# A change to a kernel

A Trainium2 kernel in Tile for eight cores. Each change is traced through the code before it is run; then its result is given, and at the end why.

## The inputs

From the reference program:

~~~python
D_MODEL = 1024
BATCH = 1
SEQ = 512
DEPTH = 1
GRID_W = 64
NA_HEADS = 8
NA_HEAD_DIM = 64
NA_WIDTH = NA_HEADS * NA_HEAD_DIM
NA_WIN_ROWS = 8
NA_WIN_COLS = 16
DIFF_HEADS = 4
DIFF_HEAD_DIM = 64
DIFF_V_DIM = 2 * DIFF_HEAD_DIM
DIFF_QK = DIFF_HEADS * 2 * DIFF_HEAD_DIM
DIFF_WIDTH = DIFF_HEADS * DIFF_V_DIM
MIX_WIDTH = NA_WIDTH + DIFF_WIDTH
IN_WIDTH = 3 * NA_WIDTH + 2 * DIFF_QK + DIFF_WIDTH
IN_SPLITS = (NA_WIDTH, 2 * NA_WIDTH, 3 * NA_WIDTH, 3 * NA_WIDTH + DIFF_QK, 3 * NA_WIDTH + 2 * DIFF_QK)
ATTN_BLOCK = 128
T5_BUCKETS = 32
T5_MAX_DIST = 128
PEER_HEADS = 8
PEER_NKEYS = 128
PEER_N = PEER_NKEYS * PEER_NKEYS
PEER_DKEY = 256
PEER_TOPK = 16
PEER_CHUNK = 128
LN_EPS = 1e-5
DN_ALPHA = (2.0 * DEPTH) ** 0.25
DN_BETA = (8.0 * DEPTH) ** -0.25
NEG_BIG = -1e30
kernel_name = "hybrid_natten_diffattn_peer_encoder"
_drawn_inputs = setup_float32
def setup_float32(seed: int = 0) -> dict:
    key = jax.random.key(0)
    ks = jax.random.split(key, 24)
    nrm = jax.random.normal
    f32 = jnp.float32
    d = D_MODEL
    return {
        "x": nrm(ks[0], (BATCH, SEQ, d), f32),
        "c": nrm(ks[1], (BATCH, d), f32),
        "w_ada": nrm(ks[2], (DEPTH, d, 6 * d), f32) * (0.2 * d ** -0.5),
        "b_ada": nrm(ks[3], (DEPTH, 6 * d), f32) * 0.01,
        "w_in": nrm(ks[4], (DEPTH, d, IN_WIDTH), f32) * d ** -0.5,
        "w_out": nrm(ks[5], (DEPTH, MIX_WIDTH, d), f32) * (MIX_WIDTH ** -0.5 * DN_BETA),
        "na_rpb": nrm(ks[6], (DEPTH, NA_HEADS, 2 * NA_WIN_ROWS - 1, 2 * NA_WIN_COLS - 1), f32) * 0.1,
        "t5_bias": nrm(ks[7], (T5_BUCKETS, DIFF_HEADS), f32) * 0.1,
        "lambda_q1": nrm(ks[8], (DEPTH, DIFF_HEAD_DIM), f32) * 0.1,
        "lambda_k1": nrm(ks[9], (DEPTH, DIFF_HEAD_DIM), f32) * 0.1,
        "lambda_q2": nrm(ks[10], (DEPTH, DIFF_HEAD_DIM), f32) * 0.1,
        "lambda_k2": nrm(ks[11], (DEPTH, DIFF_HEAD_DIM), f32) * 0.1,
        "diff_subln": 1.0 + 0.02 * nrm(ks[12], (DEPTH, DIFF_V_DIM), f32),
        "ln1_g": 1.0 + 0.02 * nrm(ks[13], (DEPTH, d), f32),
        "ln1_b": 0.02 * nrm(ks[14], (DEPTH, d), f32),
        "w_query": nrm(ks[15], (DEPTH, d, PEER_HEADS * PEER_DKEY), f32) * d ** -0.5,
        "sub_keys": nrm(ks[16], (DEPTH, 2, PEER_NKEYS, PEER_DKEY // 2), f32) * (PEER_DKEY // 2) ** -0.5,
        "expert_down": nrm(ks[17], (DEPTH, PEER_N, d), f32) * d ** -0.5,
        "expert_up": nrm(ks[18], (DEPTH, PEER_N, d), f32) * DN_BETA,
        "ln2_g": 1.0 + 0.02 * nrm(ks[19], (DEPTH, d), f32),
        "ln2_b": 0.02 * nrm(ks[20], (DEPTH, d), f32),
    }
def setup_float32(seed=0):
    import zlib
    import numpy as np
    out = dict(_drawn_inputs(seed))
    spreads = {}
    factors = {'na_rpb': 2.71,
     'lambda_k1': 4.971,
     'lambda_q2': 5.427,
     'diff_subln': 2.797,
     'ln2_g': 2.835,
     'ln2_b': 2.949}
    for name, (base, spread) in spreads.items():
        noise = np.random.default_rng([zlib.crc32(name.encode()), seed]).standard_normal(out[name].shape)
        drawn = base * np.exp(spread * noise) if base else spread * noise
        out[name] = __import__('jax').numpy.asarray(drawn.astype(out[name].dtype))
    for name, factor in factors.items():
        out[name] = (out[name] * factor).astype(out[name].dtype)
    return out
def setup_inputs():
    return {k: jnp.asarray(v).astype(jnp.bfloat16) for k, v in setup_float32(0).items()}
~~~

## The kernel

This version passes the check below. Parts that the changes do not touch are left out, as marked.

~~~python
import math
import numpy as np
import ml_dtypes
from concourse import mybir
import concourse.bass as bass
BF = mybir.dt.bfloat16
F32 = mybir.dt.float32
I32 = mybir.dt.int32
AF = mybir.ActivationFunctionType
ALU = mybir.AluOpType
AX = mybir.AxisListType
GROUPS = [list(range(8))]
DN_ALPHA = 2.0 ** 0.25
LAMBDA_INIT = 0.8 - 0.6 * math.exp(0.0)
LN_EPS = 1e-5
NEG = -1e30
CAND = [(0, 1, 16), (1, 1, 8), (2, 2, 5), (4, 4, 3), (8, 8, 1)]
NCAND = sum(n * w for _, n, w in CAND)
def input_shard_spec():
    sh = ("core_a", "core_b", "hbm")
    return {
        "w_ada": (None, None, sh),
        "b_ada": (None, sh),
        "expert_down": (None, sh, None),
        "expert_up": (None, sh, None),
    }
def _t5_onehot():
    rel = np.arange(1024) - 511
    n = np.abs(rel)
    large = 8 + sum((n >= b).astype(int) for b in (12, 16, 23, 32, 46, 64, 91))
    bucket = np.where(rel > 0, 16, 0) + np.where(n < 8, n, large)
    return (np.arange(32)[:, None] == bucket[None, :]).astype(ml_dtypes.bfloat16)
def _const_bf():
    ident = np.eye(128)
    c = np.arange(64)
    start = np.clip(c - 8, 0, 48)
    valid = (c[None, :] >= start[:, None]) & (c[None, :] < start[:, None] + 16)
    mask = np.where(valid, 0.0, NEG)
    mask = np.concatenate([mask[::-1], mask[::-1]], 0)
# ... lines 40 to 47 stand in the diff
    comb16 = 0.125 * ((p[:, None] % 16) == (p[None, :] % 16))
    f = np.concatenate([np.eye(128), comb, comb16], 1).astype(np.float32).view(np.int32)
    rev = np.broadcast_to(127 - np.arange(128), (128, 128))
    code = []
    for a0, n, w in CAND:
        for a in range(a0, a0 + n):
            for b in range(w):
                code.append(255 - (16 * a + b))
    code = np.broadcast_to(np.array(code), (128, NCAND))
    return np.concatenate([f, rev, code], 1).astype(np.int32)
def kernel(tc, ins, outs):
    nc = tc.nc
    pid = nc.partition_id()
    head = pid // 2
    V, S, G, T = nc.vector, nc.scalar, nc.gpsimd, nc.tensor
    ET = mybir.EngineType
    d_bf = nc.inline_tensor(_const_bf(), name="k_cbf")
    d_i32 = nc.inline_tensor(_const_i32(), name="k_ci32")
    d_t5 = nc.inline_tensor(_t5_onehot(), name="k_t5")
    tab = np.zeros((8, 2), np.float32)
    for r in range(8):
        tab[r] = (1.0, 0.0) if r % 2 == 0 else (0.0, -1.0)
    d_tab = nc.inline_tensor(tab, name="k_tab")
    s_rpb = nc.dram_tensor("s_rpb", [16, 128], BF, kind="Internal")
    s_t5 = nc.dram_tensor("s_t5", [1, 1024], BF, kind="Internal")
    s_x1 = nc.dram_tensor("s_x1", [64, 1024], F32, kind="Internal")
    s_mod = nc.dram_tensor("s_mod", [48, 128], F32, kind="Internal")
    def after(later, earlier):
        tc.add_manual_dep(later.ins if hasattr(later, "ins") else later,
                          (earlier.ins if hasattr(earlier, "ins") else earlier).name,
# ... lines 78 to 84 stand in the diff
        def psB(dtype=F32, shape=(128, 512)):
            return PS.tile(list(shape), dtype, name="psB", tag="B", bufs=2)
        def at(kb, shape, dtype, name):
            return BIG.tile(shape, dtype, name=name, offset=int(kb * KB))
        x_sb = at(0, [128, 4, 1024], BF, "x_sb")
        xn = at(8, [128, 4, 1024], BF, "xn")
        hT = at(16, [128, 8, 512], BF, "hT")
        wa = at(24, [128, 8, 768], BF, "wa")
        win = at(36, [128, 8, 448], BF, "win")
        wout = at(68, [128, 8, 1024], BF, "wout")
        wq = at(84, [128, 8, 2048], BF, "wq")
        dnT = at(116, [128, 8, 2048], BF, "dnT")
        every = at(148, [128, 8, 8, 64], BF, "every")
# ... lines 98 to 110 stand in the diff
        c_sb = P.tile([128, 8], BF, name="c_sb")
        brow = P.tile([1, 768], BF, name="brow")
        pad = P.tile([16, 128], BF, name="pad")
# ... lines 114 to 137 stand in the diff
            win_dma.append(nc.sync.dma_start(out=win[:, :, 64 * j:64 * j + 64],
# ... lines 139 to 150 stand in the diff
            V.reciprocal(ex[:], ex[:])
            V.tensor_mul(ex[:], ex[:], c_sb[:])
            sc = P.tile([128, 8, 2], BF, name="sc")
            V.tensor_copy(sc[:, :, 0], ex[:])
            V.tensor_sub(sc[:, :, 1], ex[:], sc[:, :, 0])
            one2 = P.tile([1, 2], BF, name="one2")
            V.memset(one2[:], 0.0)
            V.memset(one2[:, 0:1], 1.0)
            mps = psA(shape=(128, 6, 2))
            for k in range(8):
                for m in range(6):
# ... lines 162 to 175 stand in the diff
            for n in range(4):
                for h in range(2):
                    V.bn_stats(st[:, n, h, :], x_sb[:, n, 512 * h:512 * h + 512])
# ... lines 179 to 184 stand in the diff
            for d2 in range(4):
                pt = psA(BF, (128, 2, 512))
                pts.append(pt)
                for e in range(2):
                    dt = 2 * d2 + e
                    for n in range(4):
                        T.transpose(pt[:, e, 128 * n:128 * n + 128], xn[:, n, 128 * dt:128 * dt + 128], ident)
# ... lines 192 to 208 stand in the diff
                    o = 64 * (6 - 2 * qt)
                    return BBf[:, o:o + 512]
# ... lines 211 to 219 stand in the diff
            ls = P.tile([128, 2], F32, name="ls")
            V.reduce_sum(ls[:], lp[:], axis=AX.X)
            le = P.tile([128, 2], F32, name="le")
            S.activation(le[:], ls[:], AF.Exp)
            lam = P.tile([128, 1], F32, name="lam")
            V.tensor_sub(lam[:], le[:, 0:1], le[:, 1:2])
            V.tensor_scalar_add(lam[:], lam[:], LAMBDA_INIT)
            fac = P.tile([128, 1], F32, name="fac")
            V.scalar_tensor_tensor(fac[:], lam[:], tabs[:, 1:2], tabs[:, 0:1], ALU.mult, ALU.add)
            ednv = ins["expert_down"][0].rearrange("(i p) d -> p i d", p=128)
            wov = ins["w_out"][0].rearrange("(k p) e -> p k e", p=128)
            wqv = ins["w_query"][0].rearrange("(k p) e -> p k e", p=128)
            bulk = list(win_dma)
            def load(out, in_, gate=None):
                i = nc.sync.dma_start(out=out, in_=in_)
                after(i, bulk[-2])
                if gate is not None:
                    after(i, gate)
# ... lines 238 to 266 stand in the diff
            for j in range(2):
                pp = psA()
                for dt in range(8):
                    T.matmul(pp[:], win[:, dt, 128 * j:128 * j + 128], hT[:, dt, :], start=(dt == 0), stop=(dt == 7))
                if j == 0:
# ... lines 272 to 283 stand in the diff
            oN = at(171, [128, 4, 64], BF, "oN")
            oD = at(160, [128, 4, 128], F32, "oD")
            tiles = [(1, qt) for qt in range(4)] + [(0, qt) for qt in range(4)]
            pst, ptt = {}, {}
            def att_s(t):
                m, qt = tiles[t]
                sl = slice(64 * m, 64 * m + 64)
                pp = psA()
# ... lines 292 to 308 stand in the diff
                w = 128 if m else 64
                v = vD if m else vN
                po = psA(shape=(128, w))
                for kt in range(4):
                    T.matmul(po[:], ptt[t][:, kt, :], v[:, kt, :], start=(kt == 0), stop=(kt == 3))
                if m:
# ... lines 315 to 323 stand in the diff
                    att_o(t - 2)
                if t == 5:
# ... lines 326 to 348 stand in the diff
                pt = psA(BF, (128, 4, 64))
# ... lines 350 to 372 stand in the diff
                V.bn_stats(st_[:], y)
                V.bn_aggr(mv_[:], st_[:])
                V.scalar_tensor_tensor(mv_[:, 1:2], mv_[:, 0:1], mv_[:, 0:1], mv_[:, 1:2], ALU.mult, ALU.add)
                pc = psA(shape=(128, 2))
                T.matmul(pc[:], cmat, mv_[:], start=True, stop=True)
                cm = P.tile([128, 2], F32, name="cm" + tg)
                V.tensor_copy(cm[:], pc[:])
                rs = P.tile([128, 1], F32, name="rs" + tg)
                V.scalar_tensor_tensor(rs[:], cm[:, 0:1], cm[:, 0:1], cm[:, 1:2], ALU.mult, ALU.subtract)
                V.tensor_scalar(rs[:], rs[:], -1.0, LN_EPS, ALU.mult, ALU.add)
                G.tensor_tensor(rs[:], rs[:], half_t[:, 0:1], ALU.pow)
                return cm, rs
            y1 = at(162, [128, 512], F32, "y1")
            V.tensor_tensor(y1[:], py[:], gate_a[:], ALU.mult)
            V.scalar_tensor_tensor(y1[:], xo[:], DN_ALPHA, y1[:], ALU.mult, ALU.add)
            cm, rs = ln_stats(y1[:], "1", comb)
            V.scalar_tensor_tensor(y1[:], y1[:], cm[:, 0:1], rows["ln1_g"][:], ALU.subtract, ALU.mult)
            x1 = P.tile([128, 512], F32, name="x1")
            V.scalar_tensor_tensor(x1[:], y1[:], rs[:], rows["ln1_b"][:], ALU.mult, ALU.add)
            cm, rs = ln_stats(x1[:], "2", comb)
            xn1 = at(164, [128, 512], F32, "xn1")
            V.tensor_scalar(xn1[:], x1[:], cm[:, 0:1], rs[:], ALU.subtract, ALU.mult)
            pt = psA(shape=(128, 4, 128))
            for b in range(4):
                T.transpose(pt[:, b, :], xn1[:, 128 * b:128 * b + 128], identf)
            h32 = at(160, [128, 8, 64], F32, "h32")
            hv = h32[:].rearrange("p (f b) t -> p b f t", f=2)
            ptv = pt[:].rearrange("p b (f t) -> p b f t", f=2)
            def modb(ap):
                return ap.rearrange("p (f b) -> p b f", f=2).unsqueeze(3).broadcast_to([128, 4, 2, 64])
            V.tensor_tensor(hv, ptv, modb(modp1[:, 32:40]), ALU.mult)
            V.tensor_tensor(hv, hv, modb(mod[:, 24:32]), ALU.add)
            hhi = P.tile([128, 8, 64], BF, name="hhi")
            hlo = P.tile([128, 8, 64], BF, name="hlo")
            V.tensor_copy(hhi[:], h32[:])
# ... lines 408 to 428 stand in the diff
            i = nc.sync.dma_start(out=up[:, 2 * g:2 * g + 2, :], in_=eupv[:, 2 * g:2 * g + 2, :])
            after(i, bulk[-2])
            bulk.append(i)
            up_dma.append(i)
        x1r = P.tile([128, 4, 128], F32, name="x1r")
        for hf in range(2):
            nc.sync.dma_start(out=s_x1[:, 512 * hf:512 * hf + 512], in_=x1[64 * hf:64 * hf + 64, :])
        for q in range(4):
            nc.sync.dma_start(out=x1r[:, q, :], in_=bass.AP(s_x1, 16 * 1024 * q, [[128, 8], [1024, 16], [1, 128]]))
        for nm_ in ("ln2_g", "ln2_b"):
            rows[nm_] = P.tile([128, 128], BF, name="row_" + nm_)
            nc.sync.dma_start(out=rows[nm_][:], in_=bass.AP(ins[nm_].tensor if hasattr(ins[nm_], "tensor") else ins[nm_], 0, [[128, 8], [0, 16], [1, 128]]))
        recvP = [at(116 + 2 * q, [128, 1024], BF, f"recvP{q}") for q in range(4)]
        fin = [at(124 + 2 * q, [128, 1024], BF, f"fin{q}") for q in range(4)]
        with tc.collective(replica_groups=GROUPS, shared_outs=[Gr[0][:], Gr[1][:]], sems=2) as cc:
            qhi = at(80, [128, 16, 64], BF, "qhi")
            qlo = at(82, [128, 16, 64], BF, "qlo")
            sp = at(64, [128, 8, 128], I32, "sp")
            spf = sp[:].bitcast(F32)
            for g in range(2):
                pq = psB(shape=(128, 8, 64))
                for h8 in range(8):
                    hp = 8 * g + h8
                    for dt in range(8):
                        w = wq[:, dt, 128 * hp:128 * hp + 128]
                        mi = T.matmul(pq[:, h8, :], w, hhi[:, dt, :], start=(dt == 0), stop=False)
                        T.matmul(pq[:, h8, :], w, hlo[:, dt, :], start=False, stop=(dt == 7))
                if g == 0:
                    after(up_dma[0], mi)
                S.copy(qhi[:, 8 * g:8 * g + 8, :], pq[:])
                V.tensor_tensor(qlo[:, 8 * g:8 * g + 8, :], pq[:], qhi[:, 8 * g:8 * g + 8, :], ALU.subtract)
            for g in range(2):
                pS = psA(shape=(128, 4, 128))
                for hq2 in range(2):
                    for p_ in range(2):
                        for par in range(2):
                            hp = ((2 * g + hq2) * 2 + par) * 2 + p_
                            o = pS[64 * par:64 * par + 64, hq2 * 2 + p_, :]
                            T.matmul(o, qhi[:, hp, :], keysT[:, p_, :], start=True, stop=False)
                            T.matmul(o, qlo[:, hp, :], keysT[:, p_, :], start=False, stop=True)
                V.scalar_tensor_tensor(sp[:, 4 * g:4 * g + 4, :], pS[:].bitcast(I32), -128,
                                       rev.unsqueeze(1).broadcast_to([128, 4, 128]),
# ... lines 471 to 480 left out
            V.tensor_copy(idf[:], idi[:].rearrange("p (h q) k -> p h q k", q=2))
            tv = tops[:].rearrange("p (h q) k -> p h q k", q=2)
            cand = P.tile([128, 4, NCAND], F32, name="cand")
            pos = 0
            for a0, n, w in CAND:
                o = cand[:, :, pos:pos + n * w].rearrange("p h (a b) -> p h a b", a=n)
                V.tensor_tensor(o, tv[:, :, 0, a0:a0 + n].unsqueeze(3).broadcast_to([128, 4, n, w]),
                                tv[:, :, 1, 0:w].unsqueeze(2).broadcast_to([128, 4, n, w]), ALU.add)
                pos += n * w
            cci = cand[:].bitcast(I32)
            V.scalar_tensor_tensor(cci, cci, -256, code.unsqueeze(1).broadcast_to([128, 4, NCAND]),
                                   ALU.bitwise_and, ALU.bitwise_or)
            best = P.tile([128, 4, 16], F32, name="best")
            for j in range(4):
                V.max(best[:, j, 0:8], cand[:, j, :])
                V.match_replace(cand[:, j, :], best[:, j, 0:8], cand[:, j, :], -3.0e38)
                V.max(best[:, j, 8:16], cand[:, j, :])
            cdi = P.tile([128, 2, 64], I32, name="cdi")
            bi = best[:].bitcast(I32).rearrange("p h k -> p (h k)")
            V.tensor_scalar(cdi[:, 0, :], bi, 255, 255, ALU.bitwise_and, ALU.bitwise_xor)
            V.tensor_scalar(cdi[:, 1, :], cdi[:, 0, :], 15, None, ALU.bitwise_and)
            V.tensor_scalar(cdi[:, 0, :], cdi[:, 0, :], 4, None, ALU.logical_shift_right)
            cdf = P.tile([128, 2, 64], BF, name="cdf")
            V.tensor_copy(cdf[:], cdi[:])
            ge = P.tile([128, 4, 16], F32, name="ge")
            V.tensor_tensor(ge[:], best[:], best[:, :, 0:1].broadcast_to([128, 4, 16]), ALU.subtract)
            S.activation(ge[:], ge[:], AF.Exp)
            gs = P.tile([128, 4], F32, name="gs")
            V.reduce_sum(gs[:], ge[:], axis=AX.X)
            V.reciprocal(gs[:], gs[:])
            ijg = P.tile([128, 3, 64], BF, name="ijg")
            V.tensor_tensor(ijg[:, 2, :].rearrange("p (h k) -> p h k", h=4), ge[:],
                            gs[:].unsqueeze(2).broadcast_to([128, 4, 16]), ALU.mult)
            eq = at(68, [128, 64, 16], BF, "eq")
            with nc.allow_low_precision(reason="integers up to 127 with one non-zero term per sum"):
                for s_ in range(2):
                    V.tensor_tensor(eq[:], cdf[:, s_, :].unsqueeze(2).broadcast_to([128, 64, 16]),
                                    i16.unsqueeze(1).broadcast_to([128, 64, 16]), ALU.is_equal)
# ... lines 519 to 525 stand in the diff
                    sl = slice(64 * par, 64 * par + 64)
# ... lines 527 to 589 stand in the diff
                             start=(g == 0), stop=(g == 7))
# ... lines 591 to 596 stand in the diff
                V.scalar_tensor_tensor(of[:], y2[:], rs[:], rows["ln2_b"][:], ALU.mult, ALU.add)
# ... lines 598 to 608 stand in the diff
~~~

## The check

Each version is built for the chip and then run in the instruction-level simulator with its race detector on. The run must end, and the outputs must be finite and agree with the reference within bounds. A version can fail by a data race, a semaphore race, a deadlock, NaN or inf, wrong values, a read of memory that it has not written, or a refusal by the build. The simulator fills memory that was never written with NaN and refuses most reads of bytes that still belong to an earlier tile. Tile gives a tile its slot at its first write; tiles of one tag take their slots in the order in which the code first writes them, while other ready work may be reordered; a deadlock over slots is found when the kernel is built.

## Change 1, to the kernel above

~~~diff
--- before.py
+++ after.py
@@ -40,8 +40,7 @@
     z = np.zeros((128, 240))
     z[np.arange(128), 112 + np.arange(128) % 16] = 1.0
     i16 = np.broadcast_to(np.arange(16.0), (128, 16))
-    io = np.broadcast_to(np.arange(128.0), (128, 128))
-    return np.concatenate([ident, ident[::-1], mask, z, i16, io], 1).astype(ml_dtypes.bfloat16)
+    return np.concatenate([ident, ident[::-1], mask, z, i16], 1).astype(ml_dtypes.bfloat16)
 def _const_i32():
     p = np.arange(128)
     comb = 0.5 * ((p[:, None] % 64) == (p[None, :] % 64))
@@ -78,7 +77,7 @@
                           mybir.DependencyInfo(mybir.DependencyClass.Sync, mybir.DependencyReason.DATA),
                           reason="order of the loads")
     with tc.sbuf_pool(name="big", bufs=1) as BIG, tc.sbuf_pool(name="sm", bufs=1) as P, \
-            tc.psum_pool(name="ps", bufs=1) as PS, tc.manual_schedule(engines={ET.SP}):
+            tc.psum_pool(name="ps", bufs=1) as PS, tc.manual_schedule(engines={ET.SP, ET.DVE, ET.Pool}):
         KB = 1024
         def psA(dtype=F32, shape=(128, 512)):
             return PS.tile(list(shape), dtype, name="psA", tag="A", bufs=6)
@@ -98,13 +97,14 @@
         up = at(0, [128, 16, 1024], BF, "up")
         act = at(40, [128, 16, 512], BF, "act")
         Gr = [at(56, [128, 8, 512], BF, "Gr0"), at(72, [128, 8, 512], BF, "Gr1")]
-        oA = [at(84, [128, 32, 128], BF, "oA0"), at(92, [128, 32, 128], BF, "oA1")]
-        oB = [at(100, [128, 32, 128], BF, "oB0"), at(108, [128, 32, 128], BF, "oB1")]
+        iota = at(32, [128, 128, 32], BF, "iota")
+        oA = [at(84, [128, 128, 32], BF, "oA0"), at(92, [128, 128, 32], BF, "oA1")]
+        oB = [at(100, [128, 128, 32], BF, "oB0"), at(108, [128, 128, 32], BF, "oB1")]
         Gs = [at(156, [128, 8, 16, 32], BF, "Gs0"), at(164, [128, 8, 16, 32], BF, "Gs1")]
         modall = P.tile([128, 8, 6], F32, name="modall")
         recvN = at(170, [64, 8, 64], BF, "recvN")
         recvD = at(166, [64, 8, 128], F32, "recvD")
-        cbf = P.tile([128, 704], BF, name="cbf")
+        cbf = P.tile([128, 576], BF, name="cbf")
         NCI = 512 + NCAND
         ci = P.tile([128, NCI], I32, name="ci")
         onehot = at(64, [32, 1024], BF, "onehot")
@@ -114,24 +114,24 @@
         t5c = P.tile([32, 1], BF, name="t5c")
         half_t = P.tile([128, 8], F32, name="half_t")
         ident, flip, mask = cbf[:, 0:128], cbf[:, 128:256], cbf[:, 256:320]
-        zsel, i16, iota = cbf[:, 320:560], cbf[:, 560:576], cbf[:, 576:704]
+        zsel, i16 = cbf[:, 320:560], cbf[:, 560:576]
         identf = ci[:, 0:128].bitcast(F32)
         comb = ci[:, 128:256].bitcast(F32)
         comb16 = ci[:, 256:384].bitcast(F32)
         rev, code = ci[:, 384:512], ci[:, 512:]
         nc.sync.dma_start(out=c_sb[:], in_=ins["c"][0].rearrange("(p k) -> p k", k=8))
-        nc.scalar.dma_start(out=cbf[:], in_=d_bf[:, :])
         G.memset(pad[:], 0.0)
         nc.gpsimd.dma_start(out=pad[0:15, 48:79], in_=ins["na_rpb"][0].rearrange("h r c -> r h c")[:, bass.ds(pid, 1), :])
         G.memset(half_t[:], -0.5)
         for n in range(4):
             nc.sync.dma_start(out=x_sb[:, n, :], in_=ins["x"][0].rearrange("(n p) d -> p n d", p=128)[:, n, :])
         nc.sync.dma_start(out=brow[:], in_=ins["b_ada"][:, :])
-        nc.scalar.dma_start(out=onehot[:], in_=d_t5[:, :])
-        nc.scalar.dma_start(out=t5c[:], in_=ins["t5_bias"][:, bass.ds(head, 1)])
         wav = ins["w_ada"][0].rearrange("(p k) e -> p k e", k=8)
         for k in range(4):
             nc.sync.dma_start(out=wa[:, 2 * k:2 * k + 2, :], in_=wav[:, 2 * k:2 * k + 2, :])
+        nc.sync.dma_start(out=cbf[:], in_=d_bf[:, :])
+        nc.sync.dma_start(out=onehot[:], in_=d_t5[:, :])
+        nc.sync.dma_start(out=t5c[:], in_=ins["t5_bias"][:, bass.ds(head, 1)])
         wv = ins["w_in"][0].rearrange("(k p) e -> p k e", p=128)
         win_dma = []
         for j, base in ((1, 1536), (3, 2048), (0, 0), (2, 512), (4, 1024)):
@@ -139,12 +139,6 @@
                                              in_=wv[:, :, bass.ds(pid * 64 + base, 64)]))
         win_dma.append(nc.sync.dma_start(out=win[:, :, 320:448], in_=wv[:, :, bass.ds(head * 128 + 2560, 128)]))
         with tc.collective(replica_groups=GROUPS, shared_outs=[modall[:], recvN[:], recvD[:], every[:]], sems=4) as cc:
-            t5r = at(66, [1, 1024], BF, "t5r")
-            for h in range(2):
-                pp = psA(shape=(1, 512))
-                T.matmul(pp[:], t5c[:], onehot[:, 512 * h:512 * h + 512], start=True, stop=True)
-                S.copy(t5r[:, 512 * h:512 * h + 512], pp[:])
-            nc.scalar.dma_start(out=s_t5[:, :], in_=t5r[:])
             ex = P.tile([128, 8], F32, name="ex")
             S.activation(ex[:], c_sb[:], AF.Exp, scale=-1.0)
             V.tensor_scalar_add(ex[:], ex[:], 1.0)
@@ -162,14 +156,6 @@
                     T.matmul(mps[:, m, :], wa[:, k, 128 * m:128 * m + 128], sc[:, k, :], start=(k == 0 and m == 0), stop=False)
             for m in range(6):
                 T.matmul(mps[:, m, :], brow[:, 128 * m:128 * m + 128], one2[:], start=False, stop=(m == 5))
-            modl = P.tile([128, 6], F32, name="modl")
-            modl_i = V.reduce_sum(modl[:], mps[:], axis=AX.X)
-            for d in win_dma[3:]:
-                after(d, modl_i)
-            inc = cc.remote_dma_broadcast_einops(modall[:], modl[:], remote_sem=cc.sems[0], repeat="R p f -> S p R f")
-            cc.wait_inc(cc.sems[0], inc, acquire=[modall[:]])
-            mod = modall[:].rearrange("p r c -> p (r c)")
-            modp1 = P.tile([128, 48], F32, name="modp1")
             mv = P.tile([128, 4, 2], F32, name="mv")
             st = P.tile([128, 4, 2, 6], F32, name="st")
             rstd = P.tile([128, 4], F32, name="rstd")
@@ -179,6 +165,21 @@
                 V.bn_aggr(mv[:, n, :], st[:, n].rearrange("p a b -> p (a b)"))
             V.tensor_scalar_add(rstd[:], mv[:, :, 1], LN_EPS)
             G.tensor_tensor(rstd[:], rstd[:], half_t[:, 0:4], ALU.pow)
+            modl = P.tile([128, 6], F32, name="modl")
+            modl_i = V.reduce_sum(modl[:], mps[:], axis=AX.X)
+            for d in win_dma[3:]:
+                after(d, modl_i)
+            inc = cc.remote_dma_broadcast_einops(modall[:], modl[:], remote_sem=cc.sems[0], repeat="R p f -> S p R f")
+            cc.wait_inc(cc.sems[0], inc, acquire=[modall[:]])
+            mod = modall[:].rearrange("p r c -> p (r c)")
+            nc.gpsimd.dma_start(out=s_rpb[:, :], in_=pad[:])
+            modp1 = P.tile([128, 48], F32, name="modp1")
+            t5r = at(66, [1, 1024], BF, "t5r")
+            for h in range(2):
+                pp = psA(shape=(1, 512))
+                T.matmul(pp[:], t5c[:], onehot[:, 512 * h:512 * h + 512], start=True, stop=True)
+                S.copy(t5r[:, 512 * h:512 * h + 512], pp[:])
+            nc.scalar.dma_start(out=s_t5[:, :], in_=t5r[:])
             for n in range(4):
                 V.tensor_scalar(xn[:, n, :], x_sb[:, n, :], mv[:, n, 0:1], rstd[:, n:n + 1], ALU.subtract, ALU.mult)
             pts = []
@@ -192,17 +193,16 @@
             V.tensor_scalar_add(modp1[:], mod, 1.0)
             for dt in range(8):
                 pt = pts[dt // 2][:, dt % 2, :]
-                if dt % 2 == 0:
+                if dt not in (1, 4, 7):
                     V.tensor_scalar(hT[:, dt, :], pt, modp1[:, 8 + dt:9 + dt], mod[:, dt:dt + 1], ALU.mult, ALU.add)
                 else:
                     S.activation(hT[:, dt, :], pt, AF.Identity, scale=modp1[:, 8 + dt:9 + dt], bias=mod[:, dt:dt + 1])
-            nc.gpsimd.dma_start(out=s_rpb[:, :], in_=pad[:])
             BB = P.tile([128, 14, 64], BF, name="BB")
             for h in range(2):
                 nc.gpsimd.dma_start(out=BB[64 * h:64 * h + 64], in_=bass.AP(s_rpb, h * 128, [[1, 64], [128, 14], [1, 64]]))
-            V.tensor_tensor(BB[:], BB[:], mask.unsqueeze(1).broadcast_to([128, 14, 64]), ALU.add)
             TZ = P.tile([128, 896], BF, name="TZ")
             nc.gpsimd.dma_start(out=TZ[:], in_=bass.AP(s_t5, 0, [[1, 128], [1, 896]]))
+            G.tensor_tensor(BB[:], BB[:], mask.unsqueeze(1).broadcast_to([128, 14, 64]), ALU.add)
             BBf = BB[:].rearrange("p u c -> p (u c)")
             def bias(m, qt):
                 if m == 0:
@@ -211,9 +211,9 @@
                 return TZ[:, 128 * (3 - qt):128 * (3 - qt) + 512]
             lams = P.tile([128, 4, 64], BF, name="lams")
             for j, nm in enumerate(("lambda_q1", "lambda_k1", "lambda_q2", "lambda_k2")):
-                nc.gpsimd.dma_start(out=lams[:, j, :], in_=ins[nm][0:1, :].broadcast_to([128, 64]))
+                nc.sync.dma_start(out=lams[:, j, :], in_=ins[nm][0:1, :].broadcast_to([128, 64]))
             tabs = P.tile([128, 2], F32, name="tabs")
-            nc.gpsimd.dma_start(out=tabs[:], in_=d_tab[bass.ds(pid, 1), :].broadcast_to([128, 2]))
+            nc.sync.dma_start(out=tabs[:], in_=d_tab[bass.ds(pid, 1), :].broadcast_to([128, 2]))
             lp = P.tile([128, 2, 64], F32, name="lp")
             V.tensor_tensor(lp[:, 0, :], lams[:, 0, :], lams[:, 1, :], ALU.mult)
             V.tensor_tensor(lp[:, 1, :], lams[:, 2, :], lams[:, 3, :], ALU.mult)
@@ -238,29 +238,28 @@
                 bulk.append(i)
             dnr = {}
             def load_dn(g, gate=None):
-                dnr[g] = at(44 + 4 * (g % 6), [128, 2, 1024], BF, f"dnr{g}")
+                dnr[g] = at(44 + 4 * (g % 5), [128, 2, 1024], BF, f"dnr{g}")
                 load(dnr[g][:], ednv[:, 2 * g:2 * g + 2, :], gate)
             for g in range(3):
                 load_dn(g)
             keys = P.tile([128, 2, 128], BF, name="keys")
             sub = P.tile([64, 128], BF, name="sub")
             rows = {}
-            load(keys[:], ins["sub_keys"][0].rearrange("p n k -> n p k"))
-            load(sub[:], ins["diff_subln"][0:1, :].broadcast_to([64, 128]))
+            nc.sync.dma_start(out=sub[:], in_=ins["diff_subln"][0:1, :].broadcast_to([64, 128]))
             for nm in ("ln1_g", "ln1_b"):
                 rows[nm] = P.tile([128, 512], BF, name="row_" + nm)
                 for hf in range(2):
-                    load(rows[nm][64 * hf:64 * hf + 64, :], ins[nm][0:1, 512 * hf:512 * hf + 512].broadcast_to([64, 512]))
-            load(ci[:], d_i32[:, :])
+                    nc.sync.dma_start(out=rows[nm][64 * hf:64 * hf + 64, :], in_=ins[nm][0:1, 512 * hf:512 * hf + 512].broadcast_to([64, 512]))
             xo = P.tile([128, 512], BF, name="xo")
             xv = ins["x"][0].rearrange("(q r a) d -> r q a d", q=4, r=8)
             for hf in range(2):
-                load(xo[64 * hf:64 * hf + 64, :], xv[bass.ds(pid, 1), :, :, 512 * hf:512 * hf + 512])
+                nc.sync.dma_start(out=xo[64 * hf:64 * hf + 64, :], in_=xv[bass.ds(pid, 1), :, :, 512 * hf:512 * hf + 512])
+            for h in range(4):
+                load(wout[:, 2 * h:2 * h + 2, :], wov[:, 2 * h:2 * h + 2, :])
+            nc.sync.dma_start(out=ci[:], in_=d_i32[:, :])
+            nc.sync.dma_start(out=keys[:], in_=ins["sub_keys"][0].rearrange("p n k -> n p k"))
             for g in range(3, 5):
                 load_dn(g)
-            for h in range(4):
-                load(wout[:, 2 * h:2 * h + 2, :], wov[:, 2 * h:2 * h + 2, :])
-            load_dn(5)
             qk = at(156, [128, 2, 512], BF, "qk")
             vN = P.tile([128, 4, 64], BF, name="vN")
             vD = P.tile([128, 4, 128], BF, name="vD")
@@ -272,12 +271,19 @@
                     S.activation(qk[:, j, :], pp[:], AF.Copy, scale=0.125)
                 else:
                     V.tensor_copy(qk[:, j, :], pp[:])
-            for n in range(4):
-                pp = psA(shape=(128, 192))
-                for dt in range(8):
-                    T.matmul(pp[:], hT[:, dt, 128 * n:128 * n + 128], win[:, dt, 256:448], start=(dt == 0), stop=(dt == 7))
-                V.tensor_copy(vN[:, n, :], pp[:, 0:64])
-                S.copy(vD[:, n, :], pp[:, 64:192])
+            pm = psB(shape=(48, 128))
+            T.matmul(pm[:], modp1[:], identf, start=True, stop=True)
+            mrow = P.tile([48, 128], F32, name="mrow")
+            S.copy(mrow[:], pm[:])
+            nc.gpsimd.dma_start(out=s_mod[:, :], in_=mrow[:])
+            gate_a = P.tile([128, 512], F32, name="gate_a")
+            for hf in range(2):
+                nc.gpsimd.dma_start(out=gate_a[64 * hf:64 * hf + 64, :],
+                                    in_=bass.AP(s_mod, 2 * 1024 + 512 * hf, [[0, 64], [1, 512]]))
+            gate_f = P.tile([128, 128], F32, name="gate_f")
+            nc.gpsimd.dma_start(out=gate_f[:], in_=bass.AP(s_mod, 5 * 1024, [[128, 8], [0, 16], [1, 128]]))
+            subf = P.tile([64, 128], F32, name="subf")
+            G.tensor_scalar_mul(subf[:], sub[:], 1.0 - LAMBDA_INIT)
             nm = P.tile([128, 8], F32, name="nm")
             rs_ = P.tile([128, 8], F32, name="rs_")
             rl = P.tile([128, 8], F32, name="rl")
@@ -292,17 +298,14 @@
                 T.matmul(pp[:], qk[sl, 0, 128 * qt:128 * qt + 128], qk[sl, 1, :], start=True, stop=False)
                 T.matmul(pp[:], flip, bias(m, qt), start=False, stop=True)
                 V.reduce_max(nm[:, t:t + 1], pp[:], axis=AX.X, negate=True)
-                pst[t] = at(84 + t % 3, [128, 512], BF, f"pS{t}")
+                pst[t] = at(64 + t % 2, [128, 512], BF, f"pS{t}")
                 S.activation(pst[t][:], pp[:], AF.Exp, bias=nm[:, t:t + 1], accum_out=rs_[:, t:t + 1])
             def att_t(t):
                 pt = psA(BF, (128, 4, 128))
                 for kt in range(4):
                     T.transpose(pt[:, kt, :], pst[t][:, 128 * kt:128 * kt + 128], ident)
-                ptt[t] = at(87 + t % 3, [128, 4, 128], BF, f"pT{t}")
-                if t % 2 == 0:
-                    S.copy(ptt[t][:], pt[:])
-                else:
-                    V.tensor_copy(ptt[t][:], pt[:])
+                ptt[t] = at(66 + t % 2, [128, 4, 128], BF, f"pT{t}")
+                V.tensor_copy(ptt[t][:], pt[:])
                 V.reciprocal(rl[:, t:t + 1], rs_[:, t:t + 1])
             def att_o(t):
                 m, qt = tiles[t]
@@ -315,9 +318,18 @@
                     V.tensor_scalar(oD[:, qt, :], po[:], rl[:, t:t + 1], fac[:], ALU.mult, ALU.mult)
                 else:
                     S.activation(oN[:, qt, :], po[:], AF.Copy, scale=rl[:, t:t + 1])
+            def vproj(n):
+                pp = psA(shape=(128, 192))
+                for dt in range(8):
+                    T.matmul(pp[:], hT[:, dt, 128 * n:128 * n + 128], win[:, dt, 256:448], start=(dt == 0), stop=(dt == 7))
+                V.tensor_copy(vN[:, n, :], pp[:, 0:64])
+                S.copy(vD[:, n, :], pp[:, 64:192])
             for t in range(10):
                 if t < 8:
                     att_s(t)
+                if t == 0:
+                    for n in range(4):
+                        vproj(n)
                 if 1 <= t <= 8:
                     att_t(t - 1)
                 if t >= 2:
@@ -326,23 +338,23 @@
                     inc2 = cc.remote_dma_broadcast_einops(recvD[:], oD[:], remote_sem=cc.sems[2],
                                                           rearrange="R (S a) q e -> S (q a) R e", strict_dest=True, sizes={"a": 16})
                     cc.wait_inc(cc.sems[2], inc2, acquire=[recvD[:]])
+                if t == 6:
+                    od = at(156, [64, 4, 128], F32, "od")
+                    rd = recvD[:].rearrange("p (h m) e -> p h m e", m=2)
+                    G.tensor_tensor(od[:], rd[:, :, 0, :], rd[:, :, 1, :], ALU.add)
+                    sq = at(158, [64, 4, 128], F32, "sq")
+                    G.tensor_tensor(sq[:], od[:], od[:], ALU.mult)
+                    ms = P.tile([64, 4], F32, name="ms")
+                    for w in (64, 32, 16, 8, 4, 2, 1):
+                        G.tensor_tensor(sq[:, :, 0:w], sq[:, :, 0:w], sq[:, :, w:2 * w], ALU.add)
+                    G.tensor_scalar(ms[:].unsqueeze(2), sq[:, :, 0:1], 1.0 / 128, LN_EPS, ALU.mult, ALU.add)
+                    G.tensor_tensor(ms[:], ms[:], half_t[0:64, 0:4], ALU.pow)
+                    odn = P.tile([64, 4, 128], BF, name="odn")
+                    G.tensor_tensor(od[:], od[:], ms[:].unsqueeze(2).broadcast_to([64, 4, 128]), ALU.mult)
+                    G.tensor_tensor(odn[:], od[:], subf[:].unsqueeze(1).broadcast_to([64, 4, 128]), ALU.mult)
             inc1 = cc.remote_dma_broadcast_einops(recvN[:], oN[:], remote_sem=cc.sems[1],
                                                   rearrange="R (S a) q e -> S (q a) R e", strict_dest=True, sizes={"a": 16})
             cc.wait_inc(cc.sems[1], inc1, acquire=[recvN[:]])
-            od = at(156, [64, 4, 128], F32, "od")
-            rd = recvD[:].rearrange("p (h m) e -> p h m e", m=2)
-            V.tensor_tensor(od[:], rd[:, :, 0, :], rd[:, :, 1, :], ALU.add)
-            sq = at(158, [64, 4, 128], F32, "sq")
-            V.tensor_tensor(sq[:], od[:], od[:], ALU.mult)
-            ms = P.tile([64, 4], F32, name="ms")
-            V.reduce_sum(ms[:], sq[:], axis=AX.X)
-            V.tensor_scalar(ms[:], ms[:], 1.0 / 128, LN_EPS, ALU.mult, ALU.add)
-            G.tensor_tensor(ms[:], ms[:], half_t[0:64, 0:4], ALU.pow)
-            odn = P.tile([64, 4, 128], BF, name="odn")
-            subf = P.tile([64, 128], F32, name="subf")
-            V.tensor_scalar_mul(subf[:], sub[:], 1.0 - LAMBDA_INIT)
-            V.tensor_tensor(od[:], od[:], ms[:].unsqueeze(2).broadcast_to([64, 4, 128]), ALU.mult)
-            V.tensor_tensor(odn[:], od[:], subf[:].unsqueeze(1).broadcast_to([64, 4, 128]), ALU.mult)
             mixT = P.tile([128, 8, 64], BF, name="mixT")
             rNf = recvN[:].rearrange("p r e -> p (r e)")
             for j0 in (4, 0):
@@ -350,23 +362,15 @@
                 for j in range(j0, j0 + 4):
                     src = rNf[:, 128 * j:128 * j + 128] if j < 4 else odn[:, j - 4, :]
                     ti = T.transpose(pt[:, j - j0, :], src, ident[0:64, 0:64])
-                V.tensor_copy(mixT[:, j0:j0 + 4, :], pt[:])
+                if j0:
+                    S.copy(mixT[:, j0:j0 + 4, :], pt[:])
+                else:
+                    V.tensor_copy(mixT[:, j0:j0 + 4, :], pt[:])
             py = psA()
             for dt in (4, 5, 6, 7, 0, 1, 2, 3):
                 for hf in range(2):
                     T.matmul(py[64 * hf:64 * hf + 64, :], mixT[:, dt, :], wout[:, dt, 512 * hf:512 * hf + 512],
                              start=(dt == 4), stop=(dt == 3))
-            pm = psB(shape=(48, 128))
-            T.matmul(pm[:], modp1[:], identf, start=True, stop=True)
-            mrow = P.tile([48, 128], F32, name="mrow")
-            S.copy(mrow[:], pm[:])
-            nc.gpsimd.dma_start(out=s_mod[:, :], in_=mrow[:])
-            gate_a = P.tile([128, 512], F32, name="gate_a")
-            for hf in range(2):
-                nc.gpsimd.dma_start(out=gate_a[64 * hf:64 * hf + 64, :],
-                                    in_=bass.AP(s_mod, 2 * 1024 + 512 * hf, [[0, 64], [1, 512]]))
-            gate_f = P.tile([128, 128], F32, name="gate_f")
-            nc.gpsimd.dma_start(out=gate_f[:], in_=bass.AP(s_mod, 5 * 1024, [[128, 8], [0, 16], [1, 128]]))
             def ln_stats(y, tg, cmat):
                 st_ = P.tile([128, 6], F32, name="st" + tg)
                 mv_ = P.tile([128, 2], F32, name="mv" + tg)
@@ -408,21 +412,29 @@
             inc3 = cc.remote_dma_broadcast_einops(every[:], hhi[:], remote_sem=cc.sems[3], repeat="R p d t -> S p R d t")
             cc.wait_inc(cc.sems[3], inc3, acquire=[every[:]])
             V.tensor_sub(hlo[:], h32[:], hhi[:])
-            load_dn(6, ti)
-            load_dn(7)
-            for h in range(8):
-                load(wq[:, h:h + 1, :], wqv[:, h:h + 1, :])
-            for i in range(16):
+            def down_t(i):
                 t = dnr[i // 2]
                 pt = psB(BF, (128, 8, 128))
                 for dt in range(8):
                     T.transpose(pt[:, dt, :], t[:, i % 2, 128 * dt:128 * dt + 128], ident)
                 S.copy(dnT[:, :, 128 * i:128 * i + 128], pt[:])
+            for i in range(10):
+                down_t(i)
+            load_dn(5)
+            for h in range(4):
+                load(wq[:, h:h + 1, :], wqv[:, h:h + 1, :])
+            load_dn(6)
+            for h in range(4, 8):
+                load(wq[:, h:h + 1, :], wqv[:, h:h + 1, :])
+            load_dn(7)
+            for i in range(10, 16):
+                down_t(i)
             keysT = P.tile([128, 2, 128], BF, name="keysT")
             pk = psB(BF, (128, 2, 128))
             for p_ in range(2):
                 T.transpose(pk[:, p_, :], keys[:, p_, :], ident)
             S.copy(keysT[:], pk[:])
+            G.iota(iota[:], pattern=[[1, 128], [0, 32]], base=0, channel_multiplier=0, allow_small_or_imprecise_dtypes=True)
         eupv = ins["expert_up"][0].rearrange("(i p) d -> p i d", p=128)
         up_dma = []
         for g in range(8):
@@ -519,7 +531,7 @@
                     ev = eq[:].rearrange("p (h k) a -> p h k a", h=4)
                     V.tensor_tensor(ev, ev, idf[:, :, s_, :].unsqueeze(2).broadcast_to([128, 4, 16, 16]), ALU.mult)
                     V.reduce_sum(ijg[:, s_, :], eq[:], axis=AX.X)
-            ent = P.tile([128, 3, 64], F32, name="ent")
+            ent = P.tile([128, 3, 64], BF, name="ent")
             def entries():
                 pe_ = psA(shape=(128, 3, 64))
                 for par in range(2):
@@ -527,63 +539,64 @@
                     for s_ in range(3):
                         T.matmul(pe_[sl, s_, :], ijg[sl, s_, :], ident[sl, sl], start=True, stop=True)
                 V.tensor_copy(ent[:], pe_[:])
+            def onehots(ch):
+                def eb(s_):
+                    return ent[:, s_, 32 * ch:32 * ch + 32].unsqueeze(1).broadcast_to([128, 128, 32])
+                V.tensor_tensor(oA[ch][:], iota[:], eb(0), ALU.is_equal)
+                V.tensor_tensor(oA[ch][:], oA[ch][:], eb(2), ALU.mult)
+                V.tensor_tensor(oB[ch][:], iota[:], eb(1), ALU.is_equal)
             def gates(t4g):
                 ch, t4 = t4g // 8, t4g % 8
-                for t in range(4 * t4, 4 * t4 + 4):
-                    tt = 32 * ch + t
-                    V.tensor_scalar(oA[ch][:, t, :], iota, ent[:, 0, tt:tt + 1], ent[:, 2, tt:tt + 1], ALU.is_equal, ALU.mult)
-                    V.tensor_scalar(oB[ch][:, t, :], iota, ent[:, 1, tt:tt + 1], None, ALU.is_equal)
                 pg = psB(shape=(128, 4, 128))
                 for t in range(4):
-                    T.matmul(pg[:, t, :], oB[ch][:, 4 * t4 + t, :], oA[ch][:, 4 * t4 + t, :], start=True, stop=True)
-                o = Gs[ch][:].rearrange("p s i t -> p t (s i)")[:, 4 * t4:4 * t4 + 4, :]
-                if t4 % 2 == 0:
-                    V.tensor_copy(o, pg[:])
-                else:
-                    S.copy(o, pg[:])
+                    T.matmul(pg[:, t, :], oB[ch][:, :, 4 * t4 + t], oA[ch][:, :, 4 * t4 + t], start=True, stop=True)
+                S.copy(Gs[ch][:].rearrange("p s i t -> p t (s i)")[:, 4 * t4:4 * t4 + 4, :], pg[:])
                 if t4 == 7:
-                    inc = cc.remote_dma_broadcast_einops(Gr[ch][:], Gs[ch][:].rearrange("p s i t -> p s (i t)"),
-                                                         remote_sem=cc.sems[ch], rearrange="R p S f -> S p R f")
-                    cc.wait_inc(cc.sems[ch], inc, acquire=[Gr[ch][:]])
+                    inc = cc2.remote_dma_broadcast_einops(Gr[ch][:], Gs[ch][:].rearrange("p s i t -> p s (i t)"),
+                                                          remote_sem=cc2.sems[ch], rearrange="R p S f -> S p R f")
+                    cc2.wait_inc(cc2.sems[ch], inc, acquire=[Gr[ch][:]])
             def down(i):
                 pp = psA()
                 for dt in range(8):
                     T.matmul(pp[:], dnT[:, dt, 128 * i:128 * i + 128], every[:, :, dt, :], start=(dt == 0), stop=(dt == 7))
                 S.activation(act[:, i, :].rearrange("p (q r a) -> p r q a", q=4, r=8), pp[:].rearrange("p (r q a) -> p r q a", r=8, q=4),
                              AF.Gelu)
+            cc2 = cc
             with tc.manual_schedule(engines={ET.PE}):
-                nxt = 0
                 for i in range(16):
                     down(i)
-                    if i == 10:
+                    if i == 8:
                         entries()
-                    if i > 10:
-                        for _ in range(3):
-                            gates(nxt)
-                            nxt += 1
-                while nxt < 16:
-                    gates(nxt)
-                    nxt += 1
+                        onehots(0)
+                        onehots(1)
+                    if 11 <= i <= 14:
+                        gates(2 * (i - 11))
+                        gates(2 * (i - 11) + 1)
+                for t4g in range(8, 16):
+                    gates(t4g)
         with tc.collective(replica_groups=GROUPS, shared_outs=[t[:] for t in recvP + fin], sems=8) as cc:
             actv = act[:].rearrange("p i (q r a) -> p i q r a", q=4, r=8)
+            part, pfs, fst = {}, {}, {}
             def weigh(q):
                 grv = Gr[q // 2][:].rearrange("p r (i q a) -> p i q r a", i=16, q=2)
-                for i in range(16):
-                    a = actv[:, i, q]
-                    V.tensor_tensor(a, a, grv[:, i, q % 2], ALU.mult)
-            def upp(q):
+                for i in range(0, 16, 4):
+                    a = actv[:, i:i + 4, q]
+                    V.tensor_tensor(a, a, grv[:, i:i + 4, q % 2], ALU.mult)
+            def upp(q, hooks):
                 pu = [psA(), psA()]
                 for i in range(16):
                     w = act[:, i, 128 * q:128 * q + 128]
                     for hf in range(2):
                         T.matmul(pu[hf][:], w, up[:, i, 512 * hf:512 * hf + 512], start=(i == 0), stop=(i == 15))
-                part = at(132 + 2 * q, [128, 1024], BF, f"part{q}")
-                V.tensor_copy(part[:, 0:512], pu[0][:])
-                S.copy(part[:, 512:1024], pu[1][:])
-                inc = cc.remote_dma_broadcast_einops(recvP[q][:], part[:], remote_sem=cc.sems[q],
+                    if i in hooks:
+                        hooks[i]()
+                part[q] = at(132 + 2 * q, [128, 1024], BF, f"part{q}")
+                V.tensor_copy(part[q][:, 0:512], pu[0][:])
+                S.copy(part[q][:, 512:1024], pu[1][:])
+                inc = cc.remote_dma_broadcast_einops(recvP[q][:], part[q][:], remote_sem=cc.sems[q],
                                                      rearrange="R (S a) c -> S (R a) c", sizes={"a": 16})
                 cc.wait_inc(cc.sems[q], inc, acquire=[recvP[q][:]])
-            def final(q):
+            def final_a(q):
                 pf = psB(shape=(128, 128))
                 for g in range(8):
                     T.matmul(pf[:], zsel[:, 112 - 16 * g:240 - 16 * g], recvP[q][:, 128 * g:128 * g + 128],
@@ -591,6 +604,9 @@
                 y2 = P.tile([128, 128], F32, name="y2", bufs=2)
                 V.tensor_tensor(y2[:], pf[:], gate_f[:], ALU.mult)
                 V.scalar_tensor_tensor(y2[:], x1r[:, q, :], DN_ALPHA, y2[:], ALU.mult, ALU.add)
+                fst[q] = y2
+            def final_b(q):
+                y2 = fst[q]
                 cm, rs = ln_stats(y2[:], f"f{q}", comb16)
                 V.scalar_tensor_tensor(y2[:], y2[:], cm[:, 0:1], rows["ln2_g"][:], ALU.subtract, ALU.mult)
                 of = P.tile([128, 128], BF, name="of", bufs=2)
@@ -598,11 +614,15 @@
                 inc = cc.remote_dma_broadcast_einops(fin[q][:].rearrange("p (g c) -> p g c", g=8), of[:], remote_sem=cc.sems[4 + q],
                                                      repeat="R (g a) c -> S (R a) g c", sizes={"a": 16})
                 cc.wait_inc(cc.sems[4 + q], inc, acquire=[fin[q][:]])
-                nc.scalar.dma_start(out=outs[0][0][128 * q:128 * q + 128, :], in_=fin[q][:])
+                nc.sync.dma_start(out=outs[0][0][128 * q:128 * q + 128, :], in_=fin[q][:])
             with tc.manual_schedule(engines={ET.PE}):
+                weigh(0)
                 for q in range(4):
-                    weigh(q)
-                    upp(q)
+                    hooks = {}
                     if q > 0:
-                        final(q - 1)
-                final(3)
+                        hooks = {7: (lambda q=q: final_a(q - 1)), 11: (lambda q=q: final_b(q - 1))}
+                    if q < 3:
+                        hooks[3] = lambda q=q: weigh(q + 1)
+                    upp(q, hooks)
+                final_a(3)
+                final_b(3)
~~~

### Trace

1. The hunks in order.
- Constants: the `io` columns leave `_const_bf`; `cbf` goes from 704 to 576 columns. Manual schedule now covers SP, DVE and Pool.
- Map: `iota` becomes a tile at 32 KiB; `oA`/`oB` become `[128, 128, 32]`.
- Loads: `cbf`, `onehot`, `t5c`, `lams`, `tabs` move to the SP queue.
- First collective: t5 matmuls and `modl` move down, the `s_rpb` store moves up; the `hT` split changes; the `BB` add goes to Pool.
- `dnr` goes modulo 5; `wout`, `ci`, `keys` are reordered. `pm`, `mrow`, gates and `subf` move up.
- Attention: `pst` at 64 + t%2, `pT` at 66 + t%2, `vproj` inside t == 0, the `od` block on Pool at t == 6.
- `down_t` is split around loads 5 to 7. `G.iota` is added.
- `ent` becomes BF; `onehots` replaces the per-token compares; the second collective is held as `cc2`.
- Tail: `weigh` in fours, `final` split in two hooks, output store on SP.

2. Constants. 128 + 128 + 64 + 240 + 16 = 576, which matches `cbf` and the slice `cbf[:, 560:576]`. No printed line still reads column 576 or beyond. Closed.

3. Is `iota` written before its read, and free of neighbours? 128·32·2 = 8 KiB gives 32 to 40. Earlier owners are `wa` (24–36) and `win` (36–43); their last readers are the `mps` matmuls and `vproj`, both earlier in code than `G.iota`. Later tiles beside it: `up` 0–32 and `act` 40–56, which touch at the edges only. `G.iota` stands at the end of the first collective, and `onehots` reads it at i == 8 of the second. Values 0 to 127 are exact in bf16.

4. SP in order: can an SP load block something it depends on? `win_dma[3:]` wait for `modl_i`. That needs `mps`, which needs `wa`, `brow`, `sc`, all loaded or computed from loads before `win` on SP. On DVE, `modl_i` now follows `bn_stats` and `bn_aggr`, which need only `x_sb`, loaded earlier. `cbf`, `onehot`, `t5c` sit between `wa` and `win`, with no gate. `lams` and `tabs` come after `win`; the DVE products that read them follow `modl` on DVE. No cycle.

5. `rstd` crosses engines: DVE add, Pool `pow`, DVE `xn`. Pool order is `pow`, then the work of the `modall` exchange, then `s_rpb`. `modl` on DVE precedes `xn`, so the send does not wait on anything behind `pow`. Closed.

6. PSUM tag A has six slots. New first-write order: `mps`, two t5 tiles, four `pts`: seven. The seventh needs a freed slot, such as the `mps` slot, released by `modl_i`, which needs no `pts`. The t5 tiles are released by `S.copy`. `pts` wait for `modp1`, hence for `modall`, which waits for `modl` only. Tag B: `pm` is first written before `down_t(0)` and freed by `S.copy(mrow)`. Closed.

7. `pm` multiplies by `identf`, a view of `ci`. The `ci` load on SP is in code before `pm`, behind `wout` chunks at 68–84, which no earlier tile holds. Written before read. `subf` reads `sub`, loaded above it on SP. `gate_a` reads `s_mod` after the store from `mrow` on the same Pool stream, as traced DRAM accesses.

8. Attention buffers. `pst` is 1 KiB: slots 64 and 65, over `onehot` (64–66), dead after t5. `pT` 66 and 67 lie over `t5r`, dead after the `s_t5` store. t=2: `pst[2]` takes slot 64, last read by `att_t(0)` in trip 1. `ptt[2]` is written in trip 3 into slot 66, last read by `att_o(0)` in trip 2. t=7: `pst[7]` takes 65, read by `att_t(5)` in trip 6. Every releasing reader is earlier in code. `wq` at 84 no longer meets `pst`.

9. `vproj` fills `vN` and `vD` at t == 0; the first reader is `att_o(0)` at t == 2. Closed.

10. Does `od` at 156–158 overwrite `qk`, also 156–158, while `att_s(7)` has still to read it? `od` is first written at t == 6, and `att_s(7)` comes one trip later in code. The slot is handed over at the first write, once `qk` is released, and the release follows all accessors, `att_s(7)` included. So the Pool add waits for that matmul. A cycle would need `att_s(7)` to wait on Pool work behind the add. It reads `qk`, `flip` and `BB`; the Pool add into `BB` is earlier on Pool. Its PSUM slot is freed by DVE and ACT work that reads no `od`. DVE's later Pool-dependent work, the `mixT` copy and LN, follows `reduce_max` of t = 7. The wait costs time and ends.

11. Pool then sums `sq` by halves 64, 32, …, 1: 128 columns into column 0, times 1/128 plus eps, as the removed reduction did. All operands are in SBUF, legal for GpSimd. The Trainium skill's GPSIMD page warns that consecutive Pool instructions are no barrier between cores; here every operation stays on its own partitions, and Tile tracks the dependencies. The D send stands at t == 5 after `att_o(3)`, so all four `oD` slices exist. No core waits for `recvD` before sending it. The N exchange comes after `od` in code, without a cycle across cores.

12. `dnr`: g 5, 6, 7 take 44, 48, 52, freed by `down_t(0..5)`, traced earlier. Transposes 10 to 15 come after loads 5 to 7. `dnr` 3 and 4 occupy 56–64, which `Gr0` takes in the next collective, after their transposes. Closed.

13. `onehots`: `ent` holds entries on partitions and tokens on the free axis. `eb` is `[128, 128, 32]`, constant along the index axis; `iota` is constant along tokens. `oA[ch][:, :, t]` has 128 columns at step 32, giving the same matrix as the old row. `ijg` was already BF, so BF `ent` loses nothing. Regions 84–116 were `wq`, read last by the `pq` matmuls. `gates(0..7)` run at i = 11 to 14, 8 to 15 afterwards; each `t4 == 7` sends once per `ch`.

14. Tail. `cc2` keeps the second collective when `cc` is rebound. `weigh` operands are `[128, 4, 8, 16]` on both sides, four trips cover 16. Hooks: q = 1 runs `weigh(2)` at 3, `final_a(0)` at 7, `final_b(0)` at 11; q = 3 has no `weigh`. Every column block is weighed before its `upp`. `final_a(0)` waits on `recvP[0]`, filled from part 0 of each core, sent before. `y2` with two slots holds at most the current one. PSUM: `pu` two and `pc` one, of six. The SP store is last in its queue and waits on `fin[q]`.

15. Nothing found stands as a fault. The riskiest new access is the Pool write of `od` over `qk` at t == 6, closed by the release that waits for the matmul in `att_s(7)`, which needs nothing behind it on Pool. What remains is how the builder treats the hand-over in a manually ordered queue. The forecast is a pass.

Verdict before the run: it passes the check (chance of passing: 77 in 100).

### Result

The version passed the check.

## Why change 1 passed

A near version deadlocked:

~~~text
concourse.bass_interp.DeadlockException: Deadlock detected!
Tile pS0_411 (needed by I-412, InstActivation from kernel.py::302) is waiting for a slot of tag 'offset=155648 bytes=1024 bufs=1 align_bytes=32' of pool 'big' (bufs=1); live tiles on the bytes of that tag's free slots: every_120.
Tile pS1_461 (needed by I-462, InstActivation from kernel.py::302) is waiting for a slot of tag 'offset=156672 bytes=1024 bufs=1 align_bytes=32' of pool 'big' (bufs=1); live tiles on the bytes of that tag's free slots: every_120.
If tiles on the same bytes must be live at the same time, give one of them other bytes, for example with offset= or a larger ring window.
[cut]
~~~

From that version to this one:

~~~diff
--- before.py
+++ after.py
@@ -299,5 +299,5 @@
                 T.matmul(pp[:], flip, bias(m, qt), start=False, stop=True)
                 V.reduce_max(nm[:, t:t + 1], pp[:], axis=AX.X, negate=True)
-                pst[t] = at(152 + t % 2, [128, 512], BF, f"pS{t}")
+                pst[t] = at(64 + t % 2, [128, 512], BF, f"pS{t}")
                 S.activation(pst[t][:], pp[:], AF.Exp, bias=nm[:, t:t + 1], accum_out=rs_[:, t:t + 1])
             def att_t(t):
@@ -305,5 +305,5 @@
                 for kt in range(4):
                     T.transpose(pt[:, kt, :], pst[t][:, 128 * kt:128 * kt + 128], ident)
-                ptt[t] = at(154 + t % 2, [128, 4, 128], BF, f"pT{t}")
+                ptt[t] = at(66 + t % 2, [128, 4, 128], BF, f"pT{t}")
                 V.tensor_copy(ptt[t][:], pt[:])
                 V.reciprocal(rl[:, t:t + 1], rs_[:, t:t + 1])
~~~

The fragile place is where the attention scratch goes: `pst[t] = at(64 + t % 2, ...)` and `ptt[t] = at(66 + t % 2, ...)`, 1 KiB tiles covering 64 to 68 KiB. There `onehot` (64–66) and `t5r` (66–68) have finished before attention. `dnr[g] = at(44 + 4 * (g % 5), ...)` ends at 64; the old `g % 6` would have put `dnr5` at 64–68. `Gr0` ends at 64 and `wout` starts at 68.

The near version differs only in those two offsets, 152 and 154. `every` is `at(148, [128, 8, 8, 64], BF)`, 8 KiB, so 148–156. The message names offsets 155648 and 156672, which are 152 and 153 KiB, and `every_120` as the live tile. `every` is a `shared_outs` buffer of this collective, so it is likely held from the collective's opening. Its last readers are the `down` matmuls of the next collective. Its data comes from `hhi`, which depends on attention and so on `pS0`; neither can go first. That the `pT` tiles at 154 and 155 would stick too is likely; not run alone.

The deciding rule comes from the message: a tile waits while another is live on its bytes. The passing kernel before the change was protected by placing these tiles at 84 to 90, bytes of `wq`, which is loaded later.

The trace in hindsight. The forecast was right. Step 8 decided it: it put the 1 KiB tiles over `onehot` and `t5r`, both finished, and walked trips 2, 3 and 7 correctly. It did not compare the new bytes with the long-lived `shared_outs` tiles, and neither it nor step 12 notes that `g % 5` is what keeps `dnr5` off 64–68.

Step 6 is false in "`modall`, which waits for `modl` only": readers wait for the pushes of all eight cores, 2 counts each, 16 in all. Its conclusion stands.

Step 7's "as traced DRAM accesses" rests on unprinted builder behaviour. Step 15's doubt, the hand-over of `qk` to `od` in a manually ordered queue, is settled for the build and the simulator; a chip run is not run.

To carry over. When scratch tiles move to new fixed offsets, compare their byte ranges with every tile live at that point, including a collective's `shared_outs` buffers whose readers depend on the scratch, and with ring tiles whose modulus sets their last byte.
